# A change to a kernel

A Trainium2 kernel in Tile. Each change is traced through the code before it is run; then its result is given, and at the end why.

## The inputs

From the reference program:

~~~python
D_MODEL = 1024
BATCH = 1
SEQ = 128
DEPTH = 2
DEC_BATCH = 1
DEC_SEQ = 256
PAST_LEN = 128
GRID_W = 64
HEAD_DIM = 64
D_MIX = D_MODEL
GROUP_W = D_MIX // 4
H_A = GROUP_W // HEAD_DIM
H_B = GROUP_W // HEAD_DIM
KV_B = H_B // 2
H_C = GROUP_W // HEAD_DIM
KV_C = H_C // 2
D_HY = GROUP_W
HY_ORDER = 2
HY_IN = (HY_ORDER + 1) * D_HY
SHORT_CONV = 3
FILTER_EMB = 33
FILTER_FW = 64
HY_FAST_DECAY = 0.3
HY_SLOW_DECAY = 1.5
HY_TARGET = 0.01
D_FF = 256 * ((8 * D_MODEL // 3 + 255) // 256)
N_MOD = 9
MLSTM_CHUNK = 64
Q_BLOCK = 128
WINDOW = 128
ROPE_BASE = 10000.0
EPS = 1e-6
IN_SIZES = (GROUP_W, GROUP_W, GROUP_W, GROUP_W, 2 * H_A, 2 * H_A,
            GROUP_W, KV_B * HEAD_DIM, KV_B * HEAD_DIM,
            GROUP_W, KV_C * HEAD_DIM, KV_C * HEAD_DIM,
            HY_IN)
N_IN = sum(IN_SIZES)
F32 = jnp.float32
kernel_name = 'hybrid_diffusion_trunk_step'
_first_inputs = setup_inputs
_narrow_inputs = setup_inputs
~~~

The reference program's inputs, by name, type and shape:

~~~text
x_prompt: float32 [1, 128, 1024]
x_sample: float32 [1, 256, 1024]
state_mlstm_C: float32 [1, 2, 2, 4, 64, 64]
state_mlstm_n: float32 [1, 2, 2, 4, 64]
state_mlstm_m: float32 [1, 2, 2, 4]
cache_gattn_k: float32 [1, 2, 128, 2, 64]
cache_gattn_v: float32 [1, 2, 128, 2, 64]
cache_swa_k: float32 [1, 2, 128, 2, 64]
cache_swa_v: float32 [1, 2, 128, 2, 64]
c: float32 [1, 1024]
c_ctx: float32 [1024]
w_ada: float32 [2, 1024, 9216]
b_ada: float32 [2, 9216]
g_ff1: float32 [2, 1024]
w1_gate: float32 [2, 1024, 2816]
w1_up: float32 [2, 1024, 2816]
w1_down: float32 [2, 2816, 1024]
g_mix: float32 [2, 1024]
w_in: float32 [2, 1024, 2832]
b_gates: float32 [2, 16]
g_mlstm: float32 [2, 256]
g_qnorm: float32 [2, 64]
g_knorm: float32 [2, 64]
sinks: float32 [2, 4]
conv_w: float32 [2, 3, 768]
conv_b: float32 [2, 768]
filt_w1: float32 [2, 33, 64]
filt_b1: float32 [2, 64]
filt_w2: float32 [2, 64, 64]
filt_b2: float32 [2, 64]
filt_w3: float32 [2, 64, 256]
filt_b3: float32 [2, 256]
filt_freq: float32 [2, 64]
hyena_bias: float32 [2, 256]
w_out: float32 [2, 1024, 1024]
g_ff2: float32 [2, 1024]
w2_gate: float32 [2, 1024, 2816]
w2_up: float32 [2, 1024, 2816]
w2_down: float32 [2, 2816, 1024]
g_final: float32 [1024]
~~~

## The kernel

This version passes the check below. Parts that the changes do not touch are left out, as marked.

~~~python
import math
from contextlib import ExitStack
import numpy as np
import concourse.bass as bass
import concourse.tile as tile
from concourse import mybir
from concourse._compat import with_exitstack
F32 = mybir.dt.float32
F32R = mybir.dt.float32r
BF16 = mybir.dt.bfloat16
I32 = mybir.dt.int32
AF = mybir.ActivationFunctionType
ALU = mybir.AluOpType
AX = mybir.AxisListType
P = 128
DM = 1024
KD = DM // P
NP_, NS = 128, 256
NT = NP_ + NS
DEPTH = 2
# ... lines 21 to 23 left out
HD = 64
EPS = 1e-6
NEG = -1.0e30
CW = 256
KC = 4
# ... lines 29 to 33 left out
def make_constants():
# ... lines 35 to 60 left out
    half = 16
# ... lines 62 to 64 left out
    for part, pos in ((0, tok // 64), (1, tok % 64)):
# ... lines 66 to 83 left out
def trunk_kernel(ctx: ExitStack, tc: tile.TileContext, I: dict, C: dict, O: list):
    nc = tc.nc
    V, S, G, T = nc.vector, nc.scalar, nc.gpsimd, nc.tensor
    const = ctx.enter_context(tc.tile_pool(name="const", bufs=1))
# ... lines 88 to 92 left out
    sm = ctx.enter_context(tc.tile_pool(name="sm", bufs=2))
# ... lines 94 to 98 left out
    def small(name):
        return psm.tile([P, 512], F32, tag="sm", name=name)
# ... lines 101 to 112 left out
    def columns(name, loads):
        vrow = sm.tile([P, P], F32, tag="vrow", bufs=2, name="vrow" + name)
        r0 = 0
        for nm_, ap, n, eng in loads:
            eng.dma_start(out=vrow[r0:r0 + n, :], in_=ap)
            rows[nm_] = (name, r0)
            r0 += n
        def finish(pin=lambda ins: ins):
            t = const.tile([P, r0], F32, name="cols" + name)
            pv = small("pv" + name)
            pin(T.transpose(pv[:, :r0], vrow[:r0, :], ident[:r0, :r0]))
            pin(S.copy(t, pv[:, :r0]))
            ctile[name] = t
        return finish
# ... lines 127 to 129 left out
    def row128(ap):
        return ap.rearrange("l (k p) -> (l k) p", p=P)
    cols_c = columns("c", [("c", row128(I["c"]), 8, nc.sync), ("c_ctx", I["c_ctx"].rearrange("(k p) -> k p", p=P), 8, nc.scalar)])
    xst = flat(2, 3 * DM).rearrange("p (b d) -> p b d", b=3)
    for b in range(3):
        nc.sync.dma_start(out=xst[:, b, :], in_=I["x_prompt"][0] if b == 0 else I["x_sample"][0, (b - 1) * P:b * P, :])
    ident = cload("ident", [P, P], C["ident"], eng=nc.scalar)
    cols_b0 = columns("b0", [("b_ada0", row128(I["b_ada"][0:1]), 72, nc.scalar), ("g_ff1", row128(I["g_ff1"]), 16, nc.scalar)])
    ones = const.tile([P, P], F32, name="ones")
    V.memset(ones, 1.0)
    sc = const.tile([P, KD, 2], F32, name="sc")
# ... lines 141 to 144 left out
    G.memset(bmul, 1.0)
    def ada_bias(l):
        S.copy(badd[:, l, :], col(f"b_ada{l}", 0, 72))
        for i in range(3):
            p0 = (3 * i + 1) * KD
            S.activation(out=badd[:, l, p0:p0 + KD], in_=badd[:, l, p0:p0 + KD], func=AF.Identity, bias=1.0)
    def ada_gain(g, i):
        p0 = (3 * i + 1) * KD
        S.copy(bmul[:, :, p0:p0 + KD], col(g, 0, 16).rearrange("p (l k) -> p l k", l=DEPTH))
        if i != 1:
            G.memset(bmul[:, :, p0 + KD:p0 + 2 * KD], 0.5)
    def residual_in(acc, sqs):
        cols_c()
        S.activation(out=sc[:, :, 0], in_=col("c_ctx", 0, 8), func=AF.Silu)
        S.activation(out=sc[:, :, 1], in_=col("c", 0, 8), func=AF.Silu)
        for b in range(3):
            tb = slice(b * P, (b + 1) * P)
            sq = sqs[:, b, :].rearrange("p (k t) -> p k t", k=KD)
            for q in range(2):
                px = small(f"px{b}_{q}")
                for k in range(4):
                    T.transpose(px[:, k * P:(k + 1) * P], xst[:, b, (q * 4 + k) * P:(q * 4 + k + 1) * P], ident)
# ... lines 167 to 169 left out
            V.tensor_reduce(out=acc[:, tb], in_=sq.rearrange("p k t -> p t k"), axis=AX.X, op=ALU.add)
# ... lines 171 to 173 left out
    def rsqrt(a, shape, tag):
        y = sm.tile(shape, F32, tag=tag + "y", name=tag + "y")
        t = sm.tile(shape, F32, tag=tag + "t", name=tag + "t")
        ai, yi = a.bitcast(I32), y.bitcast(I32)
        V.tensor_scalar(out=yi, in0=ai, scalar1=1, scalar2=None, op0=ALU.logical_shift_right)
        V.tensor_scalar(out=yi, in0=yi, scalar1=-1.0, scalar2=float(0x5F3759DF), op0=ALU.mult, op1=ALU.add)
        for _ in range(3):
            V.tensor_tensor(out=t, in0=a, in1=y, op=ALU.mult)
            V.scalar_tensor_tensor(out=t, in0=t, scalar=-0.5, in1=y, op0=ALU.mult, op1=ALU.mult)
            V.scalar_tensor_tensor(out=y, in0=t, scalar=1.5, in1=y, op0=ALU.add, op1=ALU.mult)
# ... lines 184 to 192 left out
    def weights_split(st, nk, ncol, name):
# ... lines 194 to 196 left out
        split_ins[:] = [S.copy(hi[:, :n], st[:, :n]),
                        V.tensor_tensor(out=lo[:, :n], in0=st[:, :n], in1=hi[:, :n].bitcast(F32), op=ALU.subtract)]
        return (hi[:, :n].rearrange("p (k f) -> p k f", k=nk), lo[:, :n].rearrange("p (k f) -> p k f", k=nk))
    def prod3(out, lh, ll, rh, rl, start, stop):
        T.matmul(out, lhsT=lh, rhs=rh, start=start, stop=False)
        T.matmul(out, lhsT=lh, rhs=rl, start=False, stop=False)
        T.matmul(out, lhsT=ll, rhs=rh, start=False, stop=stop)
    def split(src, hi, lo):
        S.copy(hi, src)
        V.tensor_tensor(out=lo, in0=src, in1=hi.bitcast(F32), op=ALU.subtract)
    mod = const.tile([P, DEPTH, 72, 2], F32, name="mod")
    junk = const.tile([P, P], F32, name="junk")
    def mcol(l, part, s, k):
        return mod[:, l, part * KD + k, s:s + 1]
    def ada_load(w, l, kt, n):
        nc.sync.dma_start(out=w, in_=I["w_ada"][l][:, kt * P:(kt + n) * P].rearrange("(k p) f -> p k f", p=P))
    def ada_finish(l, kt, n, sums):
# ... lines 214 to 235 stand in the diff
        ada_load(w, l, kt, n)
        yield True
        acc = ada_acc()
        for k in range(KD):
# ... lines 240 to 246 stand in the diff
            turn[0] ^= 1
            return flat(2 * pair + turn[0], KD * n * P).rearrange("p (k f) -> p k f", k=KD)
        return stage
# ... lines 250 to 255 stand in the diff
            if self.units:
                g = ada_steps(*self.units.pop(0), self.stage)
                next(g)
                self.run.append(g)
        def __call__(self, steps):
            self.credit += steps
            while self.credit >= 1.0 and (self.run or self.units):
# ... lines 263 to 270 stand in the diff
                    self.start()
        def drain(self):
            while self.run or self.units:
                self(1.0)
    class Norm:
        def __init__(self, name, l=0, sh=0, scl=0, early=True, pair=0):
            self.name, self.l, self.sh, self.scl, self.early, self.pair = name, l, sh, scl, early, pair
            self.acc = sm.tile([P, NT], F32, tag="sqacc", bufs=1, name="acc" + name)
        def prep(self, k):
            if k == 0 and self.early:
                self.alloc_x()
            if k == 0:
                S.activation(out=self.acc, in_=x[k], func=AF.Square)
            else:
                sq = sm.tile([P, NT], F32, tag="nt", bufs=3, name="sq")
                S.activation(out=sq, in_=x[k], func=AF.Square)
                V.tensor_tensor(out=self.acc, in0=self.acc, in1=sq, op=ALU.add)
            if self.early:
                self.gained(k)
        def alloc_x(self):
            self.xh, self.xl = wide(2 * self.pair), wide(2 * self.pair + 1)
        def gained(self, k):
            t = sm.tile([P, NT], F32, tag="nt", bufs=3, name="nt")
            for s, (t0, n) in enumerate(STREAMS):
                S.activation(out=t[:, t0:t0 + n], in_=x[k][:, t0:t0 + n], func=AF.Identity, scale=mcol(self.l, self.scl, s, k))
            split(t, self.xh[:, k, :NT], self.xl[:, k, :NT])
        def rstd(self):
            return self.rms_root(self.rms_sum())
        def rms_sum(self):
            st = small("st" + self.name)
            for b in range(3):
                tb = slice(b * P, (b + 1) * P)
                T.matmul(st[:, b:b + 1], lhsT=self.acc[:, tb], rhs=ones[:, 0:1], start=True, stop=True)
            return st
        def rms_root(self, st):
            ms = sm.tile([P, 3], F32, tag="ms", name="ms")
            V.tensor_scalar(out=ms, in0=st[:, 0:3], scalar1=1.0 / DM, scalar2=EPS, op0=ALU.mult, op1=ALU.add)
            return rsqrt(ms, [P, 3], "nr")
        def shift_cols(self):
            b = mod[:, self.l, self.sh * KD:(self.sh + 1) * KD, :]
            split(b, self.xh[:, :, NT:XC], self.xl[:, :, NT:XC])
        def rbcast(self, r=None):
            r = r or self.rstd()
            dg = sm.tile([P, 3, P], F32, tag="dg", bufs=1, name="dg")
            V.tensor_tensor(out=dg, in0=bc(ident.unsqueeze(1), [P, 3, P]), in1=bc(r.unsqueeze(2), [P, 3, P]), op=ALU.mult)
            rb = small("rb" + self.name)
            T.matmul(rb[:, :NT], lhsT=ones, rhs=dg.rearrange("p b t -> p (b t)"), start=True, stop=True)
            self.r = sm.tile([P, NT], F32, tag="rbs", bufs=1, name="rbs")
            S.copy(self.r, rb[:, :NT])
# ... lines 320 to 327 left out
        def apply_k(self, k):
            t = sm.tile([P, NT], F32, tag="nt", bufs=3, name="nt")
            for s, (t0, n) in enumerate(STREAMS):
                tb, shift = slice(t0, t0 + n), mcol(self.l, self.sh, s, k)
                if k % 2:
                    if s == 0:
                        V.tensor_tensor(out=t, in0=x[k], in1=self.r, op=ALU.mult)
                    S.activation(out=t[:, tb], in_=t[:, tb], func=AF.Identity, scale=mcol(self.l, self.scl, s, k), bias=shift)
# ... lines 336 to 339 left out
                S.activation(out=self.hh[k][:, tb], in_=t[:, tb], func=AF.Identity, bias=shift)
                V.scalar_tensor_tensor(out=self.hl[k][:, tb], in0=t[:, tb], scalar=shift, in1=self.hh[k][:, tb].bitcast(F32), op0=ALU.add, op1=ALU.subtract)
    def resid(k, ps, l, part):
        for s, (t0, n) in enumerate(STREAMS):
            V.scalar_tensor_tensor(out=x[k][:, t0:t0 + n], in0=ps[:, t0:t0 + n], scalar=mcol(l, part, s, k),
                                   in1=x[k][:, t0:t0 + n], op0=ALU.mult, op1=ALU.add)
    SPLIT = 12
    def ffn(l, wg, wu, wd, gate, name, nm, nxt, units, mid=None, last=None, pre=None):
        with ExitStack() as pools:
            ht = pools.enter_context(tc.tile_pool(name="ht" + name, bufs=2, reuse_waits="tile"))
            ah, al = [], []
            def hid_tiles(i, f0, f1):
                hid = pools.enter_context(tc.tile_pool(name=f"hid{i}{name}", bufs=1, reuse_waits="tile"))
                for f in range(f0, f1):
                    for q, ts in (("h", ah), ("l", al)):
                        ts.append(hid.tile([P, NT], F32R, name=f"a{q}{f}"))
            hid_tiles(0, 0, SPLIT)
            up = Filler(units[0], stager(nm.pair))
            dn = Filler(units[1], stager(1 - nm.pair))
            ru = 8.0 * len(units[0]) / (4 * (KF // 2 - 2)) * 1.03
            rd = 8.0 * len(units[1]) / 24 * 1.03
# ... lines 361 to 363 left out
            def gate_up(j, kc):
                if (j, kc) not in ahead:
                    ahead[j, kc] = {q: weights(w_ap[l][kc * P:(kc + KC) * P, j * CW:(j + 1) * CW], KC, CW, f"{q}{name}{j}_{kc}")
                                    for q, w_ap in (("g", wg), ("u", wu))}
                return ahead[j, kc]
            joined = {}
            def join(p, m):
                sg, su, bt = ht.tile([P, NT], F32, tag="sg", name="sg"), ht.tile([P, NT], F32, tag="su", name="su"), ht.tile([P, 2, 2], F32, tag="bt", name="bt")
                for i, (q, t) in enumerate((("g", sg), ("u", su))):
                    if pre:
                        bt = pre["shift"][:, :, m, :]
                    else:
                        S.copy(bt[:, i, :], p[q][m][:, NT:XC])
# ... lines 377 to 471 left out
    def hyena_filters(fp):
# ... lines 473 to 504 left out
        yield
        cols_f(tc.keep_in_program_order)
        fr = col("filt_freq")
        def coarse(t, shape, magic, name):
            c = fp.tile(shape, F32, name=name + "c")
            f = fp.tile(shape, F32, name=name + "f")
            tc.keep_in_program_order(V.tensor_scalar(out=c, in0=t, scalar1=magic, scalar2=None, op0=ALU.add))
            V.tensor_scalar(out=c, in0=c, scalar1=magic, scalar2=None, op0=ALU.subtract)
            V.tensor_tensor(out=f, in0=t, in1=c, op=ALU.subtract)
# ... lines 514 to 516 left out
        pA, pB = small("fpsA"), small("fpsB")
        for l in range(DEPTH):
            r = slice(l * 64, (l + 1) * 64)
# ... lines 520 to 523 left out
        S.copy(sA, pA[:, :NT])
        S.copy(sB, pB[:, :NT])
        V.tensor_tensor(out=s1, in0=sA, in1=sB, op=ALU.add)
# ... lines 527 to 529 left out
        V.tensor_scalar(out=arg, in0=a1, scalar1=frc, scalar2=None, op0=ALU.mult)
# ... lines 531 to 537 left out
        yield
        ps2 = small("fps2")
        for l in range(DEPTH):
            r = slice(l * 64, (l + 1) * 64)
            T.matmul(ps2[r, :NT], lhsT=fw2[r, :], rhs=z1[r, :], start=True, stop=True)
        arg2, s2 = ftile("farg"), ftile("fs")
        V.tensor_scalar(out=s2, in0=ps2[:, :NT], scalar1=col("filt_b2"), scalar2=None, op0=ALU.add)
        V.tensor_scalar(out=arg2, in0=s2, scalar1=fr, scalar2=None, op0=ALU.mult)
# ... lines 546 to 549 left out
        yield
        for l in range(DEPTH):
            r = slice(l * 64, (l + 1) * 64)
            hb = fp.tile([P, 3, 256], F32, tag="hb", name=f"hb{l}")
            for b in range(3):
                p3 = small(f"fps3_{l}_{b}")
                T.matmul(p3[:, :256], lhsT=z2[r, b * P:(b + 1) * P], rhs=fw3[r, :], start=True, stop=True)
                V.tensor_tensor(out=hb[:, b, :], in0=p3[:, :256], in1=fb3[:, l, :], op=ALU.add)
            V.tensor_tensor(out=hb, in0=hb, in1=win, op=ALU.mult)
            for si, L, blks, nft in HPARTS:
                for f0, fn in nft:
                    yield
                    ph = small(f"ph{l}_{si}_{f0}")
                    forward_dft(ph, dftf, L, f0, fn, hb, blks, 256)
                    H = fp.tile([P, 512], F32, tag="Hst", bufs=1, name=f"H{l}_{si}_{f0}")
                    S.copy(H[:fn], ph[:fn, :])
                    hd = dram.tile([fn, 512], F32, name=f"Hd{l}_{si}_{f0}")
                    nc.gpsimd.dma_start(out=hd, in_=H[:fn])
                    Hd[l, si, f0] = hd
    def mixer_constants():
        K = {}
        wmask32 = sm.tile([P, 2 * P], F32, tag="nt", bufs=3, name="wmask32")
        nc.gpsimd.dma_start(out=wmask32, in_=C["wmask"])
        K["wmask"] = const.tile([P, 2 * P], BF16, name="wmask")
        tc.keep_in_program_order(S.copy(K["wmask"], wmask32))
        K["ident16"] = const.tile([P, P], BF16, name="ident16")
        tc.keep_in_program_order(S.copy(K["ident16"], ident))
        for nm_, ap, shape in (("gq", I["g_qnorm"], [P, DEPTH, HD]), ("gk", I["g_knorm"], [P, DEPTH, HD]),
                               ("sinks", I["sinks"], [P, DEPTH, 4])):
            K[nm_] = const.tile(shape, F32, name=nm_)
            nc.gpsimd.dma_start(out=K[nm_], in_=ap.partition_broadcast(P))
        tc.keep_in_program_order(V.tensor_scalar(out=K["gq"], in0=K["gq"], scalar1=0.125, scalar2=None, op0=ALU.mult))
        K["nsinks"] = const.tile([P, DEPTH, 4], F32, name="nsinks")
        tc.keep_in_program_order(V.tensor_scalar(out=K["nsinks"], in0=K["sinks"], scalar1=-1.0, scalar2=None, op0=ALU.mult))
        for nm_ in ("bi", "bf", "m0r"):
            K[nm_] = const.tile([GR, DEPTH], F32, name=nm_)
            G.memset(K[nm_], 0.0)
            for d in range(2):
                src = I["state_mlstm_m"][0][:, d, :] if nm_ == "m0r" else I["b_gates"][:, 4 * d + (8 if nm_ == "bf" else 0):][:, 0:4]
                nc.gpsimd.dma_start(out=K[nm_][d * GB:d * GB + 4, :], in_=src.rearrange("l h -> h l"), allow_slow_non_contiguous=True)
        return K
    GB = 32
    GR = GB + 4
    def mixer(l, K, nm, nxt, fill):
        win_l = I["w_in"][l]
        mxs = ExitStack()
        mx = mxs.enter_context(tc.tile_pool(name=f"mx{l}", bufs=1, reuse_waits="tile"))
        am = mxs.enter_context(tc.tile_pool(name=f"at{l}", bufs=1, reuse_waits="tile"))
        mes = ExitStack()
        ml = mes.enter_context(tc.tile_pool(name=f"ml{l}", bufs=1, reuse_waits="tile"))
        nm.shift_cols()
        gsml = ml.tile([P, 256], F32, name="gsml")
        nc.gpsimd.dma_start(out=gsml, in_=I["g_mlstm"][l:l + 1].partition_broadcast(P).rearrange("p o d -> p (o d)"))
        cmask = cload(f"cmask{l}", [P, 512], C["cmask"], mx)
        rope = cload(f"rope{l}", [P, 2, 2, HD], C["rope"].rearrange("(b p) a d -> p b a d", p=P), mx)
        def tok_major(ps, c0, name):
# ... lines 606 to 611 stand in the diff
                        kk = kc + k
                        T.matmul(ps[b], lhsT=hh[kk][:, tb], rhs=w[0][:, k, :], start=(kk == 0), stop=False)
                        T.matmul(ps[b], lhsT=hl[kk][:, tb], rhs=w[0][:, k, :], start=False, stop=False)
                        T.matmul(ps[b], lhsT=hh[kk][:, tb], rhs=w[1][:, k, :], start=False, stop=(kk == KD - 1))
        def head_rstd(src, nh, tag):
            ms = sm.tile([P, 3, nh], F32, tag=tag + "ms", bufs=1, name=tag + "ms")
            for b in range(3):
                sq = am.tile([P, 384], F32, tag="rt", bufs=2, name="hsq")
                S.activation(out=sq[:, :nh * HD], in_=src(b), func=AF.Square)
                V.tensor_reduce(out=ms[:, b, :], in_=sq[:, :nh * HD].rearrange("p (h d) -> p h d", h=nh), axis=AX.X, op=ALU.add)
            V.tensor_scalar(out=ms, in0=ms, scalar1=1.0 / HD, scalar2=EPS, op0=ALU.mult, op1=ALU.add)
            return rsqrt(ms, [P, 3, nh], tag)
        def to_cat(src, k0):
            for m in range(2):
                p = small("pcat")
                for b in range(3):
                    T.transpose(p[:, b * P:(b + 1) * P], src[:, b, m * P:(m + 1) * P], ident)
# ... lines 629 to 631 left out
        for i, c0 in enumerate((C_AQ, C_AK)):
            p = [mm(f"pqk{m}") for m in range(2)]
            for kc in range(0, KD, KC):
                w = weights(win_l[kc * P:(kc + KC) * P, c0:c0 + CW], KC, CW, f"aqk{l}{i}{kc}")
                if i == 0 and kc:
                    rr = nm.rstd()
                for k in range(KC) if kc and i == 0 else (None,):
                    for m in range(2):
                        for k_ in (range(KC) if k is None else (k,)):
                            kk = kc + k_
                            prod3(p[m][:, :XC], w[0][:, k_, m * P:(m + 1) * P], w[1][:, k_, m * P:(m + 1) * P], nm.xh[:, kk, :], nm.xl[:, kk, :], kk == 0, kk == KD - 1)
                if i == 0 and kc:
# ... lines 644 to 648 left out
        def qk_scaled():
            for i in range(4):
# ... lines 651 to 654 left out
                for s, (t0, n) in enumerate(STREAMS):
                    S.activation(out=qk[:, i, t0:t0 + n], in_=qk[:, i, t0:t0 + n], func=AF.Identity, bias=bt[:, s:s + 1], scale=c)
# ... lines 657 to 659 left out
        G.memset(gpad, 0.0)
        G.tensor_copy(out=gpad.rearrange("p (k g f) -> p k g f", k=KD, g=4)[:, :, :, 0:4], in_=gw.rearrange("p k (g f) -> p k g f", g=4))
        gwh, gwl = weights_split(gpad, KD, P, f"gates{l}")
        pg = small("gates")
# ... lines 664 to 666 left out
        def grow(tag):
            return ml.tile([GR, NT], F32, tag=tag, bufs=1 if tag == "ga" else 2, name="g" + tag)
        fg, la, Br, ar, Mr = (grow(t) for t in ("E", "E", "nb", "ga", "nb"))
        S.copy(fg, pg[64:64 + GR, :NT])
        V.tensor_scalar(out=fg, in0=fg, scalar1=K["bf"][:, l:l + 1], scalar2=None, op0=ALU.add)
        V.scalar_tensor_tensor(out=la, in0=fg, scalar=-1.0, in1=fg, op0=ALU.mult, op1=ALU.min)
        S.activation(out=la, in_=la, func=AF.Exp)
        S.activation(out=la, in_=la, func=AF.Ln, bias=1.0)
        V.scalar_tensor_tensor(out=fg, in0=fg, scalar=0.0, in1=la, op0=ALU.min, op1=ALU.subtract)
        def scan(o, i, inits, **ops):
            for r in (slice(0, GB), slice(GB, GR)):
                for (t0, n), init in zip(STREAMS, inits):
                    f = lambda t: t[r, t0:t0 + n] if r.start == 0 else t[r, t0:t0 + n][:, ::-1]
                    one = lambda: bc(ones[r, 0:1], [r.stop - r.start, n])
                    V.tensor_tensor_scan(out=f(o), data0=f(i) if o is Mr else one(), data1=f(i), initial=init if isinstance(init, float) else init[r], **ops)
        scan(Br, fg, (0.0, 0.0), op0=ALU.mult, op1=ALU.add)
        V.scalar_tensor_tensor(out=ar, in0=pg[0:GR, :NT], scalar=K["bi"][:, l:l + 1], in1=Br, op0=ALU.add, op1=ALU.subtract)
        scan(Mr, ar, (0.0, K["m0r"][:, l:l + 1]), op0=ALU.max, op1=ALU.max)
        mrd = dram.tile([8, NT], F32, name=f"mrd{l}")
        for d in range(2):
            nc.gpsimd.dma_start(out=mrd[d * 4:d * 4 + 4, :], in_=Mr[d * GB:d * GB + 4, :])
        mt, wr = grow("E"), grow("E")
# ... lines 689 to 695 stand in the diff
        for i, t in enumerate((ar, em, wr)):
            for b in range(3):
                T.transpose(pr[:, (3 * i + b) * GR:(3 * i + b + 1) * GR], t[:, b * P:(b + 1) * P], ident[:GR, :GR])
        gt = mx.tile([P, 3, 3, 8], F32, name="gt")
        prv = pr[:, 0:9 * GR].rearrange("p (i b g) -> p i b g", i=3, b=3)
        for d in range(2):
            for i in range(3):
                S.copy(gt[:, i, :, d * 4:d * 4 + 4], prv[:, i, :, d * GB:d * GB + 4])
        at, emt, wi = gt[:, 0], gt[:, 1], gt[:, 2, 1:3]
        pvo = [mm(f"pvo{b}") for b in range(3)]
        tok_major(pvo, C_AV, f"avo{l}")
        va = ml.tile([P, 3, 4, HD + 1], F32, name="va")
        so = ml.tile([P, 3, 256], F32, name="so")
        G.memset(va[:, :, :, HD:HD + 1], 1.0)
        for b in range(3):
            S.copy(va[:, b, :, 0:HD], pvo[b][:, 0:256].rearrange("p (h d) -> p h d", h=4))
        for b in range(3):
            S.activation(out=so[:, b, :], in_=pvo[b][:, 256:512], func=AF.Sigmoid)
        V.tensor_tensor(out=so, in0=so, in1=bc(gsml.unsqueeze(1), [P, 3, 256]), op=ALU.mult)
        Cn = ml.tile([P, 2, 2, HD + 1], F32, name="Cn")
        for d in range(2):
            for par in range(2):
                nc.gpsimd.dma_start(out=Cn[par * 64:par * 64 + 64, d, :, 0:HD],
                                    in_=I["state_mlstm_C"][0, l, d].rearrange("(hh par) d e -> par d hh e", par=2)[par])
                nc.gpsimd.dma_start(out=Cn[par * 64:par * 64 + 64, d, :, HD:HD + 1],
                                    in_=I["state_mlstm_n"][0, l, d].rearrange("(hh par) (d o) -> par d hh o", par=2, o=1)[par],
                                    allow_slow_non_contiguous=True)
        scP = ml.tile([P, 4, P], F32, name="scP")
        for par in range(2):
            pP = small("pP")
            r = slice(par * 64, par * 64 + 64)
            for c in range(2):
                T.matmul(pP[:, c * P:(c + 1) * P], lhsT=qk[r, 2 + c, 0:NP_], rhs=qk[r, c, 0:NP_], start=True, stop=True)
            S.copy(scP[:, par::2, :], pP[:, 0:256].rearrange("p (h t) -> p h t", h=2))
        kS = ml.tile([P, 4, HD], F32, name="kS")
        pk = small("pk")
        for m in range(2):
            T.transpose(pk[:, m * P:(m + 1) * P], qk[:, 2 + m, 0:NP_], ident)
        S.copy(kS, pk[:, 0:256].rearrange("p (h d) -> p h d", h=4))
        kw = ml.tile([P, 2, 4, HD], F32, name="kw")
        hs = ml.tile([P, 3, 256], F32, name="hs")
        for h in range(4):
            r, c = slice((h % 2) * 64, (h % 2) * 64 + 64), h // 2
            pS = small("pS")
# ... lines 740 to 743 left out
            for d in range(2):
                g = d * 4 + h
                nb = ml.tile([P, NT], F32, tag="nb", bufs=2, name="nb")
                nc.gpsimd.dma_start(out=nb, in_=mrd[g].partition_broadcast(P))
                E = ml.tile([P, 512], F32, tag="E", bufs=2, name="E")
                a = lambda b: at[:, b, g:g + 1]
                tsw = nb[:, NP_:NT].rearrange("p (b t) -> p b t", b=2)[:, ::-1, :]
                md = cmask[:, 128:256] if d == 0 else cmask[:, 256:384]
                def diff(o, i, bias, mask):
                    V.scalar_tensor_tensor(out=o, in0=i, scalar=bias, in1=mask, op0=ALU.subtract, op1=ALU.add)
                two = lambda ap: ap.rearrange("p (b t) -> p b t", b=2)
                diff(E[:, 0:128], nb[:, 0:NP_], a(0), md)
                if d == 0:
                    diff(two(E[:, 128:384]), tsw, a(1), two(cmask[:, 0:256]))
                    diff(E[:, 384:512], nb[:, 256:384], a(2), md)
                else:
                    diff(E[:, 128:256], nb[:, 128:256], a(1), md)
# ... lines 761 to 765 left out
                po = small("poq")
# ... lines 767 to 773 left out
                G.memset(num[:, 0, :], 0.0)
                V.tensor_tensor(out=num[:, 1:3, :], in0=po[:, 195:325].rearrange("p (b e) -> p b e", b=2),
                                in1=bc(wi[:, :, g:g + 1], [P, 2, HD + 1]), op=ALU.mult)
                V.tensor_tensor(out=num, in0=po[:, 0:195].rearrange("p (b e) -> p b e", b=3), in1=num, op=ALU.add)
# ... lines 778 to 784 left out
                else:
                    V.tensor_tensor(out=num[:, :, 0:HD], in0=num[:, :, 0:HD], in1=bc(den.unsqueeze(2), [P, 3, HD]), op=ALU.mult)
                    V.tensor_tensor(out=hv, in0=hv, in1=num[:, :, 0:HD], op=ALU.add)
        rh = head_rstd(lambda b: hs[:, b, :], 4, "mh")
        V.tensor_tensor(out=so, in0=so, in1=hs, op=ALU.mult)
        V.tensor_tensor(out=hs.rearrange("p b (h d) -> p (b h) d", h=4), in0=so.rearrange("p b (h d) -> p (b h) d", h=4),
                        in1=bc(rh.rearrange("p b h -> p (b h)").unsqueeze(2), [P, 12, HD]), op=ALU.mult)
        to_cat(hs, 0)
        for d in range(2):
            pc = small("pc")
# ... lines 795 to 797 left out
            S.copy(cs, pc[:HD, 0:260].rearrange("p (h e) -> p h e", h=4))
            nc.gpsimd.dma_start(out=O[2][0, l, d].rearrange("h d e -> d h e"), in_=cs[:, :, 0:HD])
            nc.gpsimd.dma_start(out=O[3][0, l, d].rearrange("h (d o) -> d h o", o=1), in_=cs[:, :, HD:HD + 1], allow_slow_non_contiguous=True)
        def attention(grp):
# ... lines 802 to 804 left out
            kc = am.tile([P, 2 * HD], F32, tag="kc", name="kc")
# ... lines 806 to 912 left out
        def hyena_in(m):
            ps = {}
            for g in (1, 2, 0):
                c0 = C_DU + g * 256 + m * P
                w = weights(win_l[:, c0:c0 + P], KD, P, f"du{l}{m}{g}")
                fill(6)
# ... lines 919 to 923 left out
            for g in (1, 2, 0):
                t6 = 2 * g + m
                u = hy.tile([P, UW], F32, tag="hu", bufs=2, name="hu")
                for c in (0, 129, 386):
                    G.memset(u[:, c:c + 1], 0.0)
                for t0, n, o0 in SEGS:
                    S.copy(u[:, o0:o0 + n], ps[g][:, t0:t0 + n])
# ... lines 931 to 933 left out
                V.tensor_scalar(out=o[:, 1:1 + n], in0=u[:, 1:1 + n], scalar1=cw(1), scalar2=col("conv_b", l * 6 + t6), op0=ALU.mult, op1=ALU.add)
                V.scalar_tensor_tensor(out=o[:, 1:1 + n], in0=u[:, 0:n], scalar=cw(0), in1=o[:, 1:1 + n], op0=ALU.mult, op1=ALU.add)
                V.scalar_tensor_tensor(out=o[:, 1:1 + n], in0=u[:, 2:2 + n], scalar=cw(2), in1=o[:, 1:1 + n], op0=ALU.mult, op1=ALU.add)
# ... lines 937 to 939 left out
        def hyena(m, uc):
            Hs = {}
            for key in ((0, 0), (1, 0), (1, 128)):
                hd = Hd[l, key[0], key[1]]
                Hs[key] = hy.tile([P, 2, P], F32, tag=f"Hs{key[0]}_{key[1]}", name="Hs")
# ... lines 945 to 947 left out
            pz = small("pz")
            for b, t0 in enumerate((1, 130, 258)):
                T.transpose(pz[:, b * P:(b + 1) * P], z[:, t0:t0 + P], ident)
            S.copy(zt, pz[:, :NT].rearrange("p (b c) -> p b c", b=3))
            yt = {}
            for si, L, blks, nft in HPARTS:
                for f0, fn in nft:
                    pX = small("pX")
# ... lines 956 to 962 left out
                    Y = hy.tile([P, 2, P], F32, tag=f"Y{si}_{f0}", name="Y")
                    V.tensor_tensor(out=Y[:fn, 0, :], in0=pa[:fn, 0, :], in1=pa[:fn, 1, :], op=ALU.subtract)
                    V.tensor_tensor(out=Y[:fn, 1, :], in0=pb[:fn, 0, :], in1=pb[:fn, 1, :], op=ALU.add)
                    yt[si, f0] = Y
            py = small("py")
# ... lines 968 to 973 left out
            for t0, n, o0 in SEGS:
                V.scalar_tensor_tensor(out=yd[:, t0:t0 + n], in0=z[:, o0:o0 + n], scalar=col("hy_b", l * 2 + m), in1=py[:, t0:t0 + n], op0=ALU.mult, op1=ALU.add)
# ... lines 976 to 979 left out
        fill.drain()
        for q in range(2):
            p = [mm(f"pwo{m}") for m in range(4)]
            for i, k0 in enumerate((0, 2, 4, 6)):
                w = weights(I["w_out"][l][k0 * P:(k0 + 2) * P, q * 512:(q + 1) * 512], 2, 512, f"wo{l}{q}{k0}")
# ... lines 985 to 993 left out
    def units(l, k0, k1):
        return [(l, k, min(3, k1 - k)) for k in range(k0, k1, 3)]
    n0 = Norm("a0", 0, 0, 1)
    p0 = {"g": [mm(f"pg{m}") for m in range(2)], "u": [mm(f"pu{m}") for m in range(2)]}
    p0["shift"] = sm.tile([P, 2, 2, 2], F32, tag="shift", bufs=1, name="shift")
    K = {}
    def start(sp):
        w0, wa = {}, {}
        def load_ada(part, cc):
            wa[part, cc] = sp.tile([P, KD, CW], F32, tag="w", name="wst0")
            ada_load(wa[part, cc], 0, part * KD + 2 * cc, 2)
        rows_ = {}
        def ada_pe(part, cc):
            for _ in ada_pe_halves(part, cc):
                pass
        def ada_pe_halves(part, cc):
            pr = small("adar")
            for k in range(KD):
# ... lines 1012 to 1018 stand in the diff
            pm = small("adat")
            for m in range(2):
                T.transpose(pm[:, 2 * m:2 * m + 2], rows_[part, cc][:, m * P:(m + 1) * P], ident[:2, :2])
            ada_finish(0, part * KD + 2 * cc, 2, pm[:, :4])
        def gained(k0, k1):
            for k in range(k0, k1):
                n0.gained(k)
        def applied(cc):
            for k in (2 * cc, 2 * cc + 1):
                n0.apply_k(k)
        def applied(cc):
            ks = (2 * cc, 2 * cc + 1)
            ts = [sm.tile([P, NT], F32, tag="nt", bufs=3, name="nt") for _ in ks]
            for k, t in zip(ks, ts):
                for s, (t0, n) in enumerate(STREAMS):
                    tb = slice(t0, t0 + n)
                    V.scalar_tensor_tensor(out=t[:, tb], in0=x[k][:, tb], scalar=mcol(0, n0.scl, s, k), in1=n0.r[:, tb], op0=ALU.mult, op1=ALU.mult)
            for k, t in zip(ks, ts):
                for s, (t0, n) in enumerate(STREAMS):
                    S.activation(out=n0.hh[k][:, t0:t0 + n], in_=t[:, t0:t0 + n], func=AF.Identity, bias=mcol(0, n0.sh, s, k))
            for k, t in zip(ks, ts):
                for s, (t0, n) in enumerate(STREAMS):
                    tb = slice(t0, t0 + n)
                    V.scalar_tensor_tensor(out=n0.hl[k][:, tb], in0=t[:, tb], scalar=mcol(0, n0.sh, s, k), in1=n0.hh[k][:, tb].bitcast(F32), op0=ALU.add, op1=ALU.subtract)
        def products(cc):
            for k in (2 * cc, 2 * cc + 1):
                for m in range(2):
                    for q in "gu":
                        w = w0[q, k // KC]
                        prod3(p0[q][m][:, :NT], w[0][:, k % KC, m * P:(m + 1) * P], w[1][:, k % KC, m * P:(m + 1) * P],
                              n0.xh[:, k, :NT], n0.xl[:, k, :NT], k == 0, k == KD - 1)
        def load_w(kc):
            for q in "gu":
                w0[q, kc] = weights_load(I["w1_gate" if q == "g" else "w1_up"][0][kc * KC * P:(kc + 1) * KC * P, 0:CW], KC, CW, f"pre{q}{kc}")
        def load_next():
            return {q: weights_load(I["w1_gate" if q == "g" else "w1_up"][0][0:KC * P, CW:2 * CW], KC, CW, f"pre1{q}") for q in "gu"}
        def split_next(st):
            p0["ahead"] = {(1, 0): {q: weights_split(st[q], KC, CW, f"pre1{q}") for q in "gu"}}
        def split_w(kc):
            for q in "gu":
                w0[q, kc] = weights_split(w0[q, kc], KC, CW, f"pre{q}{kc}")
        def ada_dve(part, cc):
            acc = ada_acc()
# ... lines 1062 to 1068 stand in the diff
            shr = sp.tile([P, KD, 34], F32R, tag="shr", bufs=1, name="shr")
            G.memset(sh, 0.0)
            fold = sp.tile([34, 2], F32, tag="fold", bufs=1, name="fold")
            G.memset(fold, 0.0)
            S.copy(fold[0:2, :], ident[0:2, 0:2])
# ... lines 1074 to 1085 stand in the diff
                        for n, h in ((34, 0), (2, 1)) if k < KD - 1 else ((2, 1), (34, 0)):
                            T.matmul(pr[:n, i * CW:(i + 1) * CW], lhsT=shr[:, k, 0:n], rhs=w[h][:, k % KC, :], start=(i == 0 and k == 0 and h == 0), stop=(i == 1 and k == KD - 1 and h == 0))
                if kc == 0:
                    yield
            row = sp.tile([34, 2 * CW], F32, tag="shrow", bufs=1, name="shrow")
            S.copy(row, pr[:34, :])
            pm = small("shcol")
            for i in range(4):
                T.matmul(pm[:, 2 * i:2 * i + 2], lhsT=row[:, i * P:(i + 1) * P], rhs=fold, start=True, stop=True)
            S.copy(p0["shift"], pm[:, 0:8].rearrange("p (q m s) -> p q m s", q=2, m=2))
            yield
        load_ada(1, 0)
        load_ada(1, 1)
        load_w(0)
        load_ada(1, 2)
        load_ada(1, 3)
        load_w(1)
        residual_in(n0.acc, flat(3, 3 * DM).rearrange("p (b d) -> p b d", b=3))
        n0.alloc_x()
        n0.alloc_h()
        for cc in range(4):
            load_ada(0, cc)
# ... lines 1108 to 1113 stand in the diff
        ada_pe_finish(1, 0)
        st = n0.rms_sum()
        gained(0, 2)
        next(a11)
        r = n0.rms_root(st)
        ada_pe_finish(1, 1)
# ... lines 1120 to 1159 stand in the diff
    filters = hyena_filters(fps.enter_context(tc.tile_pool(name="filt", bufs=1, side="right", reuse_waits="tile")))
    next(filters)
# ... lines 1162 to 1167 stand in the diff
                pass
            fps.close()
    def later():
        pin = tc.keep_in_program_order
# ... lines 1172 to 1184 stand in the diff
        nm, nx = nx, Norm(f"b{l}", l, 6, 7, pair=1 - nx.pair)
        mixer(l, K, nm, nx, Filler(plan["m", l], small_stage))
        nm = nx
        nx = Norm("a1", 1, 0, 1, pair=nm.pair) if l == 0 else Norm("fin", early=False, pair=nm.pair)
        ffn(l, I["w2_gate"], I["w2_up"], I["w2_down"], 8, f"b{l}", nm, nx, plan["b", l])
        nm = nx
    gfin = wst.tile([P, WCH], F32, tag="wst", name="gfin")
    nc.gpsimd.dma_start(out=gfin, in_=I["g_final"].unsqueeze(0).partition_broadcast(P).rearrange("p o d -> p (o d)"))
    r = nm.rstd()
    for b in range(3):
        y = wst.tile([P, WCH], F32, tag="wst", name=f"y{b}")
        for q in range(2):
            p = small("pfin")
            for k in range(4):
                T.transpose(p[:, k * P:(k + 1) * P], x[q * 4 + k][:, b * P:(b + 1) * P], ident)
# ... lines 1200 to 1202 left out
_INS = ['x_prompt', 'x_sample', 'state_mlstm_C', 'state_mlstm_n', 'state_mlstm_m',
        'cache_gattn_k', 'cache_gattn_v', 'cache_swa_k', 'cache_swa_v', 'c', 'c_ctx',
        'w_ada', 'b_ada', 'g_ff1', 'w1_gate', 'w1_up', 'w1_down', 'g_mix', 'w_in', 'b_gates',
# ... lines 1206 to 1210 left out
def kernel(**inputs):
# ... lines 1212 to 1214 left out
    arrays, ins, consts, outs = {}, {}, {}, []
    for name in _INS:
        a = np.ascontiguousarray(inputs[name])
        arrays[f"in_{name}_dram"] = a
        ins[name] = nc.dram_tensor(f"in_{name}_dram", a.shape, mybir.dt.from_np(a.dtype), kind="ExternalInput").ap()
    for name, a in make_constants().items():
        a = np.ascontiguousarray(a)
        arrays[f"const_{name}_dram"] = a
        consts[name] = nc.dram_tensor(f"const_{name}_dram", a.shape, mybir.dt.from_np(a.dtype), kind="ExternalInput").ap()
    for i, shape in enumerate(_OUTS):
        outs.append(nc.dram_tensor(f"out_{i}_dram", shape, F32, kind="ExternalOutput").ap())
    with tile.TileContext(nc) as tc:
        trunk_kernel(tc, ins, consts, outs)
    r = _run(nc, [arrays], core_ids=[0])
    return tuple(r.results[0][f"out_{i}_dram"] for i in range(len(_OUTS)))
~~~

## The check

Each version is built for the chip and then run in the instruction-level simulator with its race detector on. The run must end, and the outputs must be finite and agree with the reference within bounds. A version can fail by a data race, a semaphore race, a deadlock, NaN or inf, wrong values, a read of memory that it has not written, or a refusal by the build. The simulator fills memory that was never written with NaN and refuses most reads of bytes that still belong to an earlier tile. Tile gives a tile its slot at its first write; tiles of one tag take their slots in the order in which the code first writes them, while other ready work may be reordered; a deadlock over slots is found when the kernel is built.

## Change 1, to the kernel above

~~~diff
--- before.py
+++ after.py
@@ -214,22 +214,39 @@
         mp = mod[:, l, kt:kt + n, :]
         V.tensor_tensor(out=mp, in0=sums.rearrange("p (k s) -> p k s", s=2), in1=bc(badd[:, l, kt:kt + n].unsqueeze(2), [P, n, 2]), op=ALU.add)
         V.tensor_tensor(out=mp, in0=mp, in1=bc(bmul[:, l, kt:kt + n].unsqueeze(2), [P, n, 2]), op=ALU.mult)
+    last_step = [None]
     def ada_product(acc, w, n, k):
         for s in range(2):
             if k == 0:
-                V.tensor_scalar(out=acc[:, s, :n * P], in0=w[:, 0, :], scalar1=sc[:, 0, s:s + 1], scalar2=None, op0=ALU.mult)
+                last_step[0] = V.tensor_scalar(out=acc[:, s, :n * P], in0=w[:, 0, :], scalar1=sc[:, 0, s:s + 1], scalar2=None, op0=ALU.mult)
             else:
-                V.scalar_tensor_tensor(out=acc[:, s, :n * P], in0=w[:, k, :], scalar=sc[:, k, s:s + 1], in1=acc[:, s, :n * P], op0=ALU.mult, op1=ALU.add)
+                last_step[0] = V.scalar_tensor_tensor(out=acc[:, s, :n * P], in0=w[:, k, :], scalar=sc[:, k, s:s + 1], in1=acc[:, s, :n * P], op0=ALU.mult, op1=ALU.add)
     def ada_acc():
         return sm.tile([P, 2, 3 * P], F32, tag="adacc", bufs=2, name="adacc")
-    def ada_reduce(acc, l, kt, n):
+    def ada_reduce_now(acc, l, kt, n):
         pm = sm.tile([P, 6], F32, tag="adasum", bufs=2, name="adasum")
         for s in range(2):
             pt = small(f"ada{l}_{kt}")
             for m in range(n):
                 T.transpose(pt[:, m * P:(m + 1) * P], acc[:, s, m * P:(m + 1) * P], ident)
             for m in range(n):
-                S.activation(out=junk, in_=pt[:, m * P:(m + 1) * P], func=AF.Identity, accum_out=pm[:, 2 * m + s:2 * m + s + 1])
+                S.activation(out=junk[:, 0:P], in_=pt[:, m * P:(m + 1) * P], func=AF.Identity, accum_out=pm[:, 2 * m + s:2 * m + s + 1])
+        ada_finish(l, kt, n, pm[:, :2 * n])
+    def ada_reduce(acc, l, kt, n):
+        c = n * P
+        fold = sm.tile([P, 3 * P], F32, tag="adfold", bufs=1, name="adfold")
+        nc.gpsimd.dma_start(out=fold[0:64, :c], in_=acc[64:128, 0, :c])
+        nc.gpsimd.dma_start(out=fold[64:128, :c], in_=acc[0:64, 1, :c])
+        for s in range(2):
+            h = slice(64 * s, 64 * s + 64)
+            G.tensor_tensor(out=fold[h, :c], in0=acc[h, s, :c], in1=fold[h, :c], op=ALU.add)
+        yield False
+        pm = sm.tile([P, 6], F32, tag="adasum", bufs=2, name="adasum")
+        pt = small(f"ada{l}_{kt}")
+        for m in range(n):
+            T.transpose(pt[:, m * P:(m + 1) * P], fold[:, m * P:(m + 1) * P], ident)
+        for m in range(2 * n):
+            S.activation(out=junk[:, 0:64], in_=pt[:, m * 64:(m + 1) * 64], func=AF.Identity, accum_out=pm[:, m:m + 1])
         ada_finish(l, kt, n, pm[:, :2 * n])
     def ada_steps(l, kt, n, stage):
         w = stage(n)
@@ -240,7 +257,9 @@
             ada_product(acc, w, n, k)
             if k < KD - 1:
                 yield True
-        ada_reduce(acc, l, kt, n)
+        red = ada_reduce(acc, l, kt, n)
+        next(red)
+        yield red
     def stager(pair):
         turn = [0]
         def stage(n):
@@ -250,6 +269,7 @@
     def small_stage(n):
         return wst.tile([P, WCH], F32, tag="wst", name="wada").rearrange("p (k f) -> p k f", k=KD)
     class Filler:
+        late = []
         def __init__(self, units, stage):
             self.units, self.stage, self.run, self.credit = list(units), stage, [], 0.0
         def start(self):
@@ -263,8 +283,18 @@
                 self.credit -= 1.0
                 while len(self.run) < 2 and self.units:
                     self.start()
-                if next(self.run[0], None) is None:
+                red = next(self.run[0])
+                if red is not True:
                     self.run.pop(0)
+                    self.late.append([6, red])
+                self.flush(1)
+        def flush(self, steps):
+            for t in list(self.late):
+                t[0] -= steps
+                if t[0] < 0:
+                    self.late.remove(t)
+                    with tc.issue_after(last_step[0].ins):
+                        next(t[1], None)
         def begin(self):
             for _ in range(2):
                 if len(self.run) < 2:
@@ -606,6 +636,7 @@
             for kc in range(0, KD, 2):
                 w = weights(win_l[kc * P:(kc + 2) * P, c0:c0 + 512], 2, 512, f"{name}{kc}")
                 fill(6)
+                fill.flush(99)
                 for b in range(3):
                     tb = slice(b * P, (b + 1) * P)
                     for k in range(2):
@@ -689,7 +720,7 @@
         V.tensor_tensor(out=mt, in0=Mr, in1=Br, op=ALU.add)
         for d, t in ((0, NP_ - 1), (1, 0)):
             nc.gpsimd.dma_start(out=O[4][0, l, d].rearrange("(h o) -> h o", o=1), in_=mt[d * GB:d * GB + 4, t:t + 1], allow_slow_non_contiguous=True)
-        em = grow("nb")
+        em = mt
         S.activation(out=em, in_=mt, func=AF.Exp, scale=-1.0)
         S.activation(out=wr, in_=Mr, func=AF.Exp, scale=-1.0, bias=K["m0r"][:, l:l + 1])
         pr = small("prow")
@@ -1012,7 +1043,7 @@
                 if k == KD // 2:
                     yield
                 T.matmul(pr[:2, :CW], lhsT=sc[:, k, :], rhs=wa[part, cc][:, k, :], start=(k == 0), stop=(k == KD - 1))
-            rows_[part, cc] = sm.tile([2, CW], F32, tag="adarow", bufs=2, name="adarow")
+            rows_[part, cc] = sp.tile([2, CW], F32, tag="adarow", bufs=2, name="adarow")
             S.copy(rows_[part, cc], pr[:2, :CW])
             yield
         def ada_pe_finish(part, cc):
@@ -1062,7 +1093,7 @@
             for k in range(KD):
                 ada_product(acc, wa[part, cc], 2, k)
                 yield
-            ada_reduce(acc, 0, part * KD + 2 * cc, 2)
+            ada_reduce_now(acc, 0, part * KD + 2 * cc, 2)
             yield
         def shift_rows():
             sh = sp.tile([P, KD, 34], F32, tag="sh", bufs=1, name="sh")
@@ -1074,12 +1105,11 @@
             S.copy(fold[32:34, :], ident[32:34, 32:34])
             yield
             pr = small("shrow")
+            b = mod[:, 0, 0:KD, :]
+            S.copy(shr[:, :, 0:2], b)
+            V.tensor_tensor(out=sh[:, :, 32:34], in0=b, in1=shr[:, :, 0:2].bitcast(F32), op=ALU.subtract)
+            S.copy(shr[:, :, 2:34], sh[:, :, 2:34])
             for kc in range(0, KD, KC):
-                b = mod[:, 0, kc:kc + KC, :]
-                at = slice(kc, kc + KC)
-                S.copy(shr[:, at, 0:2], b)
-                V.tensor_tensor(out=sh[:, at, 32:34], in0=b, in1=shr[:, at, 0:2].bitcast(F32), op=ALU.subtract)
-                S.copy(shr[:, at, 2:34], sh[:, at, 2:34])
                 for i, q in enumerate("gu"):
                     for k in range(kc, kc + KC):
                         w = w0[q, k // KC]
@@ -1108,6 +1138,10 @@
         next_w = load_next()
         shift = shift_rows()
         next(shift)
+        def steps(g, n):
+            for _ in range(n):
+                next(g)
+        a00, a01 = ada_dve(0, 0), ada_dve(0, 1)
         ada_pe(1, 0)
         a11 = ada_pe_halves(1, 1)
         next(a11)
@@ -1120,40 +1154,42 @@
         split_w(0)
         ada_pe(1, 2)
         gained(2, 4)
+        split_w(1)
         products(0)
         ada_pe_finish(1, 2)
-        split_w(1)
+        steps(a00, 1)
         gained(4, 6)
         ada_pe(1, 3)
+        steps(a00, 1)
         ada_pe_finish(1, 3)
-        a00 = ada_dve(0, 0)
-        for _ in range(KD // 2):
-            next(a00)
-        gained(6, 8)
         products(1)
+        steps(a00, 1)
+        gained(6, 7)
+        steps(a00, 1)
+        gained(7, 8)
+        steps(a00, 4)
+        ada_pe(0, 2)
+        steps(a01, 2)
+        next(a00)
+        ada_pe_finish(0, 2)
+        products(2)
+        steps(a01, 2)
         n0.rbcast(r)
-        for _ in range(KD // 2):
-            next(a00)
-        ada_pe(0, 1)
-        next(a00)
-        ada_pe_finish(0, 1)
-        ada_pe(0, 2)
+        steps(a01, 4)
+        ada_pe(0, 3)
+        next(a01)
+        ada_pe_finish(0, 3)
+        products(3)
         next(shift)
+        applied(0)
+        applied(1)
         split_next(next_w)
-        ada_pe_finish(0, 2)
-        ada_pe(0, 3)
-        applied(0)
-        ada_pe_finish(0, 3)
-        products(2)
-        applied(1)
         next(shift)
-        products(3)
         applied(2)
         applied(3)
     cols_m = columns("m", [("conv_w", I["conv_w"].rearrange("l j (k p) -> (l j k) p", p=P), 36, nc.gpsimd),
                            ("conv_b", row128(I["conv_b"]), 12, nc.gpsimd), ("hy_b", row128(I["hyena_bias"]), 4, nc.gpsimd),
                            ("g_mix", row128(I["g_mix"]), 16, nc.gpsimd), ("g_ff2", row128(I["g_ff2"]), 16, nc.gpsimd)])
-    cols_b1 = columns("b1", [("b_ada1", row128(I["b_ada"][1:2]), 72, nc.gpsimd)])
     with tc.tile_pool(name="start", bufs=6, reuse_waits="tile") as sp, tc.manual_schedule():
         start(sp)
     fps = ExitStack()
@@ -1162,6 +1198,8 @@
     def between(j, half):
         if j == 0:
             later()
+        if j == 3 and not half:
+            latest()
         next(filters, None)
         if j == SPLIT // 2 - 1 and half:
             for _ in filters:
@@ -1172,13 +1210,16 @@
         cols_m(pin)
         ada_gain("g_mix", 1)
         ada_gain("g_ff2", 2)
-        cols_b1(pin)
+        b1.append(columns("b1", [("b_ada1", row128(I["b_ada"][1:2]), 72, nc.gpsimd)]))
+        K.update(mixer_constants())
+    b1 = []
+    def latest():
+        b1[0](tc.keep_in_program_order)
         ada_bias(1)
-        K.update(mixer_constants())
     nm = n0
-    plan = {("a", 0): (units(0, 16, 43), units(0, 43, 64)), ("m", 0): [],
+    plan = {("a", 0): (units(0, 16, 46), units(0, 46, 64)), ("m", 0): [],
             ("b", 0): (units(0, 64, 72) + units(1, 0, 18), units(1, 18, 36)),
-            ("a", 1): (units(1, 36, 54), units(1, 54, 72)), ("m", 1): [], ("b", 1): ([], [])}
+            ("a", 1): (units(1, 36, 57), units(1, 57, 72)), ("m", 1): [], ("b", 1): ([], [])}
     for l in range(DEPTH):
         nx = Norm(f"m{l}", l, 3, 4, pair=nm.pair)
         ffn(l, I["w1_gate"], I["w1_up"], I["w1_down"], 2, f"a{l}", nm, nx, plan["a", l], between if l == 0 else None, pre=p0 if l == 0 else None)
~~~

### Trace

1. Hunks in order.
 - `ada_product` records `last_step[0]`. The old reduction becomes `ada_reduce_now`. The new `ada_reduce` is a generator with tile `fold` (tag `adfold`, bufs=1), two GpSimd DMAs and two GpSimd adds.
 - `ada_steps` yields the reduction. `Filler` gains class list `late` and `flush`. `tok_major` calls `fill.flush(99)`.
 - `em = mt` replaces a third `nb` tile.
 - `adarow` moves from `sm` to `sp`. `ada_dve` uses `ada_reduce_now`.
 - `shift_rows` reads all of `mod[:, 0, 0:KD, :]` at once.
 - `start` is reordered: units (0,0) and (0,1) go to the Vector path, (0,2) and (0,3) to PE.
 - `cols_b1` is created in `later()` and finished in `latest()` at j == 3. The unit ranges of `plan` change.

2. Arithmetic of `fold`. With c = 384 for n=3, `fold[0:64]` receives `acc[64:128, 0]`, then `acc[0:64, 0]` is added. `fold[64:128]` receives `acc[0:64, 1]`, then `acc[64:128, 1]` is added. Both halves are written in full by DMA before any read. The transpose puts stream 0 in columns 0..63 of each 128 block and stream 1 in 64..127. The loop over `2 * n` sums 64 columns into `pm[:, m]`, so index 2m+s holds block m, stream s, which is the layout that `sums.rearrange("p (k s) -> p k s", s=2)` expects. The sums match the old ones.

3. Legality. `G.tensor_tensor` takes `acc[h, s, :c]` and `fold[h, :c]`, both SBUF and both starting at partition 0 or 64; there is no PSUM operand. DMA SBUF to SBUF over 64 partitions carries no cast, and the gpsimd queue may issue it. Pool after Pool is not a barrier by itself per the Trainium skill's GPSIMD page, but the two adds work on disjoint partitions, and the dependency on the DMA is a tile dependency that receives a semaphore. `pt` uses at most 384 fp32 columns, within one 512-column bank. `junk[:, 0:64]` fits [P, P].

4. Can two `fold` tiles be pending with bufs=1? A unit gives one `yield True` to `start`, then seven in the loop, then `red` on the eighth step. On `red`, the entry begins at 6 and `flush(1)` makes it 5 in the same step. Six more steps take it to -1, and the second half is issued. The next `red` comes eight steps after the first, since `run[1]` has only done its load. The transposes of fold 1 are therefore traced before the DMA of fold 2, and the slot frees in code order.

5. Does `next(self.run[0])` ever raise StopIteration? The eighth step returns a generator, `red is not True`, and the unit is popped. The next call goes to another unit, started above by `while len(self.run) < 2`. With no unit left the outer `while` ends. No raise.

6. Late entries at phase ends. `late` is on the class, so `dn` flushes what `up` left. After a0 the last unit (61..63) is pending; mixer 0 has no units, so `fill(6)` does nothing and `fill.flush(99)` takes it to below 0 in the first `tok_major`, called for `pvo`. `nm.shift_cols()` at mixer entry reads part 3, kt 24..31, long done. After a1 the last unit (69..71) goes the same way; part 8 is read in ffn b1.

7. In b0, `up` ends with unit (1, 15..17), whose kt 15 is column 7 of part 1, read by Norm a1's `gained(7)` in the down phase. `rd` is 8*6/24*1.03 = 2.06 steps a call, so about three calls flush it. The lines of the down loop are left out; the division by 24 shows enough calls in that phase. The leftover (33..35) of b0's `dn` is flushed within the first steps of a1's `up`, before Norm m1 needs part 4.

8. Coverage of `plan`: 16..46..64, then 64..72, 0..18, 18..36, 36..57, 57..72. No gap, no overlap. 30 columns are ten units; `ru` = 80/36*1.03 = 2.29, and 36 times that gives 82 steps for 80.

9. `em = mt`. `mt` is written by V, read by two O[4] DMAs, then `S.activation(out=em, in_=mt, ...)` overwrites in place. The write after the DMA read is a tile dependency and waits. Printed lines after that use only `em`, in `(ar, em, wr)`. Tag `E` had `fg`, `la`, now `mt`, `wr`; `fg` is last read by `scan(Br, fg, ...)`, before. Tag `nb` now has just `Br`, `Mr` before the loop, one fewer.

10. Order in `start`. `gained(0, 2)` follows finish(1,0); `gained(2, 4)` follows finish(1,1); `gained(4, 6)` follows finish(1,2); `gained(6, 7)` and `gained(7, 8)` follow finish(1,3). `products(0)` reads k=0,1 with `split_w(0)` done; `products(1)` k=2,3; `products(2)` k=4,5 with `split_w(1)` done; `products(3)` k=6,7. Every `xh`, `xl` is written before it is read. Steps of a00: 1+1+1+1+4 = 8, then `next(a00)` reduces. a01: 2+2+4 = 8, then `next(a01)`.

11. `next(shift)` (second) reads kt 0..7 of `mod`: 0,1 from a00, 2,3 from a01, 4,5 from finish(0,2), 6,7 from finish(0,3). All four precede it. `sh` columns 2..31 are zero from the memset. `applied` reads `n0.r`, made by `n0.rbcast(r)` before. Is `split_next` able to take slots of `w0` kc=0 too early? Their last reader, shift kc=0, is traced before it, as is `products(1)`, so no wait runs backwards. `adarow` rows are each finished before the third is written.

12. `vrow`, bufs=2: c, b0, m, f, b1. m takes c's slot, f takes b0's, b1 takes m's, and `cols_m(pin)` precedes its creation. `b1[0]` finishes at j == 3; `ada_bias(1)` follows it. The first use of `badd[:, 1]` is in ffn b0. `b1` and `latest` are bound before `ffn` calls `between`. The calling lines of `mid` are left out.

13. Space: `sm` gains 1536 bytes and loses 2048; `start` gains 2048. The total cannot be formed from the printed lines.

14. `tc.issue_after(last_step[0].ins)` puts edges from later Vector instructions to an already traced one, so with the dependencies in traced order alone no cycle arises.

15. Weighing: no certain fault appears. The riskiest access is the single `adfold` slot with its delayed reader; `self.late.append([6, red])` against eight steps per unit closes it. Residual doubt lies in left-out down loops and space. The forecast is that the version will pass.

Verdict before the run: it passes the check (chance of passing: 77 in 100).

### Result

The version passed the check.

## Why change 1 passed

A near version read memory that it had not written, or went out of bounds:

~~~text
RuntimeError: Attempt to read data for sbuf tensor mod_103 (id: 15) accessed memory that's partially uninitialized
~~~

From that version to this one:

~~~diff
--- before.py
+++ after.py
@@ -1094,5 +1094,5 @@
                 ada_product(acc, wa[part, cc], 2, k)
                 yield
-            ada_reduce(acc, 0, part * KD + 2 * cc, 2)
+            ada_reduce_now(acc, 0, part * KD + 2 * cc, 2)
             yield
         def shift_rows():
~~~

It could most easily have broken where `ada_reduce` became a generator function. Its body now holds `yield False`, so a plain call builds a generator object and runs nothing: no DMA, no add, no `ada_finish`. That is a rule of Python, read from the code.

`ada_dve` makes a plain call. The line `ada_reduce_now(acc, 0, part * KD + 2 * cc, 2)` keeps it right, because that function has no `yield` and reaches `ada_finish(l, kt, n, pm[:, :2 * n])` at once. In `ada_steps` the generator is advanced by `next(red)` and finished by `flush`.

The near version differs only by calling `ada_reduce` there. `a00` and `a01` then run their products, but layer 0's `mod` entries kt 0 to 3 are never written, while kt 4 to 7 come from `ada_pe_finish`. The message names `mod_103` as "partially uninitialized", which fits. It does not name the reader; likely it is the first copy of the shift columns in `shift_rows`.

On a chip. No chip run of this version is shown, and a pass in the simulator leaves that open.

The trace in hindsight. Steps 10 and 11 decided it: `next(a00)` and `next(a01)` reduce, so kt 0 to 3 of `mod` are written before the second `next(shift)`. Step 1 noted that `ada_dve` uses `ada_reduce_now`, but no step asked what a plain call of the new generator would do, and step 15 ranked the `adfold` slot first instead. Recounted: eight steps per unit, six more flush steps from 5 to -1, 82 steps against 80, and 1+1+1+1+4 = 8 all hold. Steps 6, 7, 8 and 12 leaned on left-out lines (residual, down loop, call count, `columns` for f), and step 13 on an unformed total. The pass settles space and initialisation for the simulated run.

To carry over. When a change puts a `yield` into a helper, check every caller: one that still makes a plain call runs nothing, so the tile that the helper should write stays unwritten for its later readers.
